# A change to a kernel

A Trainium2 kernel in raw Bass for eight cores. Each change is traced through the code before it is run; then its result is given, and at the end why.

## The inputs

From the reference program:

~~~python
D_MODEL = 1024
BATCH = 8
SEQ = 4096
DEPTH = 2
RET_HEADS = 4
RET_HEAD_DIM = D_MODEL // RET_HEADS
RET_WIDTH = RET_HEADS * RET_HEAD_DIM
RET_CHUNK = 128
ROPE_BASE = 10000.0
CONV_CH = D_MODEL
CONV_K = 3
SWA_HEAD_DIM = 64
SWA_Q_HEADS = D_MODEL // SWA_HEAD_DIM
SWA_KV_HEADS = SWA_Q_HEADS // 8
SWA_WIDTH = SWA_Q_HEADS * SWA_HEAD_DIM
SWA_WINDOW = 128
SWA_BLOCK = 128
N_BRANCH = 3
D_FF = 2816
MACARON_WEIGHT = 0.5
N_MOD = 9
EPS = 1e-6
RET_COLS = 4 * RET_WIDTH
CONV_COLS = 3 * CONV_CH
SWA_COLS = (SWA_Q_HEADS + 2 * SWA_KV_HEADS) * SWA_HEAD_DIM
GATE_COLS = N_BRANCH * D_MODEL
OFF_CONV = RET_COLS
OFF_SWA = OFF_CONV + CONV_COLS
OFF_GATE = OFF_SWA + SWA_COLS
IN_COLS = OFF_GATE + GATE_COLS
kernel_name = 'hybrid_retention_shortconv_swa_macaron'
def setup_inputs(seed: int = 0) -> dict:
    key = jax.random.key(seed)
    ks = jax.random.split(key, 24)
    f32 = jnp.float32
    def nrm(k, shape, scale):
        return jax.random.normal(k, shape, f32) * scale
    def gain(k, shape):
        return 1.0 + 0.05 * jax.random.normal(k, shape, f32)
    Dm = D_MODEL
    return {
        'x': nrm(ks[0], (BATCH, SEQ, Dm), 1.0),
        'c': nrm(ks[1], (BATCH, Dm), 1.0),
        'ada_w': nrm(ks[2], (DEPTH, Dm, N_MOD * Dm), 0.5 * Dm ** -0.5),
        'ada_b': nrm(ks[3], (DEPTH, N_MOD * Dm), 0.02),
        'ffn1_norm': gain(ks[4], (DEPTH, Dm)),
        'ffn1_w1': nrm(ks[5], (DEPTH, Dm, D_FF), Dm ** -0.5),
        'ffn1_w3': nrm(ks[6], (DEPTH, Dm, D_FF), Dm ** -0.5),
        'ffn1_w2': nrm(ks[7], (DEPTH, D_FF, Dm), D_FF ** -0.5),
        'mix_norm': gain(ks[8], (DEPTH, Dm)),
        'w_in': nrm(ks[9], (DEPTH, Dm, IN_COLS), Dm ** -0.5),
        'conv_w': nrm(ks[10], (DEPTH, CONV_K, CONV_CH), CONV_K ** -0.5),
        'swa_sinks': nrm(ks[11], (DEPTH, SWA_Q_HEADS), 1.0),
        'p_ret': nrm(ks[12], (DEPTH, RET_WIDTH, Dm), RET_WIDTH ** -0.5),
        'p_conv': nrm(ks[13], (DEPTH, CONV_CH, Dm), CONV_CH ** -0.5),
        'p_swa': nrm(ks[14], (DEPTH, SWA_WIDTH, Dm), SWA_WIDTH ** -0.5),
        'w_out': nrm(ks[15], (DEPTH, Dm, Dm), Dm ** -0.5),
        'ffn2_norm': gain(ks[16], (DEPTH, Dm)),
        'ffn2_w1': nrm(ks[17], (DEPTH, Dm, D_FF), Dm ** -0.5),
        'ffn2_w3': nrm(ks[18], (DEPTH, Dm, D_FF), Dm ** -0.5),
        'ffn2_w2': nrm(ks[19], (DEPTH, D_FF, Dm), D_FF ** -0.5),
        'final_norm': gain(ks[20], (Dm,)),
    }
~~~

## The kernel

This version passes the check below. Parts that the changes do not touch are left out, as marked.

~~~python
import contextlib
import numpy as np
import concourse.bass as bass
import concourse.mybir as mybir
from concourse.bass_utils import run_bass_kernel_spmd
F32 = mybir.dt.float32
BF16 = mybir.dt.bfloat16
I32 = mybir.dt.int32
AF = mybir.ActivationFunctionType
ALU = mybir.AluOpType
AX = mybir.AxisListType
D = 1024
SEQ = 4096
NCORE = 8
DEPTH = 2
TT = 512
DFF = 2816
NBLK = DFF // 128
RET_H = 4
EPS = 1e-6
IN_COLS = 11520
OFF_CONV = 4096
OFF_SWA = OFF_CONV + 3072
OFF_GATE = OFF_SWA + 1280
NW = 6
NTF = 11
NTB = 8
NCF = 521
NCB = 512
U_ADA = 36
U_F13 = 22
U_F2 = 16
U_IN = 45
U_P = 16
class Sched:
    ENGS = ("pe", "act", "dve", "pool", "sp")
    HOP = 0.15
    def __init__(self, nc):
        self.nc = nc
        self.ops = {e: [] for e in self.ENGS}
        self.last_w = {}
        self.readers = {}
        self.chan_n = {}
        self.chan_last = {}
        self.clk = dict.fromkeys(self.ENGS, 0.0)
        self.dma_clk = 0.0
        self.fin = {}
        self.made = {}
        self.busy = {}
        self.pe_us = 0.0
    def _collect(self, reads, writes):
        deps = {}
        for r in reads:
            t = self.last_w.get(r)
            assert t is not None, r
            deps[t] = True
        for w in writes:
            t = self.last_w.get(w)
            if t is not None and t not in deps:
# ... lines 60 to 63 left out
        return deps
    def _commit(self, token, key, reads, writes, end):
        self.fin[token] = end
        for r in reads:
            self.readers.setdefault(r, {})[key] = token
            self.busy[r] = max(self.busy.get(r, 0.0), end)
        for w in writes:
            self.last_w[w] = token
            self.readers[w] = {}
            self.made[w] = end
            self.busy[w] = end
    def op(self, eng, fn, reads=(), writes=(), us=0.0):
        deps = self._collect(reads, writes)
        idx = len(self.ops[eng])
        token = ("c", eng, idx)
        self.ops[eng].append(dict(fn=fn, deps=deps, kind="c"))
        start = max([self.clk[eng]] + [self.fin[t] + (self.HOP if t[0] == "d" or t[1] != eng else 0.0) for t in deps])
        self.clk[eng] = start + us
        if eng == "pe":
            self.pe_us += us
        self._commit(token, eng, reads, writes, start + us)
        return token
    def dma(self, q, fn, reads=(), writes=(), chan=None, nbytes=0):
        deps = self._collect(reads, writes)
        prev = self.chan_last.get(chan)
        if prev is not None:
            deps.setdefault(prev, True)
        k = self.chan_n.get(chan, 0) + 1
        self.chan_n[chan] = k
        token = ("d", chan, k)
        self.chan_last[chan] = token
        self.ops[q].append(dict(fn=fn, deps=deps, kind="d", chan=chan))
        start = max([self.clk[q]] + [self.fin[t] + self.HOP for t in deps])
        self.clk[q] = start + (0.6 if q == "pool" else 0.1)
        self.dma_clk = max(self.dma_clk, start + 1.0) + nbytes / 300e3
        self._commit(token, ("d", chan), reads, writes, self.dma_clk + 1.0)
        return token
    def emit(self, final_tokens=()):
        nc = self.nc
        need = {e: set() for e in self.ENGS}
        for e in self.ENGS:
            for o in self.ops[e]:
                for t, raw in o["deps"].items():
                    if t[0] == "c":
                        if t[1] == e and e == "pe":
                            continue
                        need[t[1]].add(t[2])
        for t in final_tokens:
            if t[0] == "c":
                need[t[1]].add(t[2])
# ... lines 114 to 121 left out
        sem_e = {e: es.enter_context(nc.semaphore("s_" + e)) for e in ("pe", "act", "dve", "pool")}
        sem_c = {ch: es.enter_context(nc.semaphore("d_%d" % i)) for i, ch in enumerate(self.chan_n)}
        handles = {"pe": nc.tensor, "act": nc.scalar, "dve": nc.vector, "pool": nc.gpsimd, "sp": nc.sync}
        self.nwaits = 0
        def run_stream(e, extra_final=False):
            h = handles[e]
            known = {}
            for i, o in enumerate(self.ops[e]):
# ... lines 130 to 144 left out
                if o["kind"] == "d":
                    ins.then_inc(sem_c[o["chan"]], 16)
                elif (e, i) in vals:
                    ins.then_inc(sem_e[e], 1)
# ... lines 149 to 156 left out
            def _(x):
                run_stream("sp", extra_final=True)
            @block.tensor
            def _(x):
                run_stream("pe")
            @block.scalar
            def _(x):
                run_stream("act")
            @block.vector
            def _(x):
                run_stream("dve")
            @block.gpsimd
            def _(x):
                run_stream("pool")
        es.close()
def _pack_stationary(W, col_chunks, rowperm=None):
    if rowperm is not None:
        W = W[rowperm]
    out = np.empty((len(col_chunks), 128, 8, 128), np.float32)
    Wr = W.reshape(8, 128, W.shape[1])
    for c, cols in enumerate(col_chunks):
        if isinstance(cols, slice):
            blk = Wr[:, :, cols]
        else:
            blk = Wr[:, :, cols]
        out[c] = blk.transpose(1, 0, 2)
    return out
def _pair_units(chunks):
    n2 = chunks.shape[0]
    assert n2 % 2 == 0
    u = chunks.reshape(n2 // 2, 2, 128, 8, 128).transpose(0, 2, 1, 3, 4)
    return u.reshape(n2 // 2 * 128, 2048)
def _sl(a, n=128):
    return slice(a, a + n)
def _swa_q_cols(c):
    return np.concatenate([OFF_SWA + c * 64 + np.arange(64), OFF_SWA + (c + 8) * 64 + np.arange(64)])
_SWA_ROWPERM = np.array([(kc + 8 * (p // 64)) * 64 + p % 64 for kc in range(8) for p in range(128)])
def _layer_units_in(w_in):
    units = []
    for hd in range(RET_H):
        base = hd * 256
# ... lines 198 to 205 left out
    for c2 in range(4):
        ch = _pack_stationary(w_in, [_sl(OFF_CONV + (2 * c2) * 128), _sl(OFF_CONV + (2 * c2 + 1) * 128)])
        units.append(_pair_units(ch))
    for c2 in range(4):
# ... lines 210 to 214 left out
        for c2 in range(4):
# ... lines 216 to 219 left out
    return u
def _sq_units(W, rowperm=None):
    ch = _pack_stationary(W, [_sl(c * 128) for c in range(8)], rowperm)
    return _pair_units(ch)
def _ffn13_units(w1, w3):
    a = w1.reshape(8, 128, NBLK, 128).transpose(2, 1, 0, 3)
    b = w3.reshape(8, 128, NBLK, 128).transpose(2, 1, 0, 3)
    u = np.stack([a, b], axis=2)
    return np.ascontiguousarray(u).reshape(NBLK * 128, 2048)
def _ffn2_units(w2):
    a = w2.reshape(NBLK, 128, 8, 128).transpose(2, 1, 0, 3)
    a = a.reshape(8, 128, 2, 11, 128).transpose(0, 2, 1, 3, 4)
    return np.ascontiguousarray(a).reshape(16 * 128, 1408)
def _ada_units(ada_w):
    ch = ada_w.reshape(8, 128, 72, 128).transpose(2, 1, 0, 3)
    return _pair_units(np.ascontiguousarray(ch))
def _fm(v):
    return np.ascontiguousarray(v.reshape(-1, 128).T)
def _const_tables(seq):
    h = np.arange(RET_H, dtype=np.float64)
    gam = 1.0 - np.exp2(-5.0 - h)
    i = np.arange(128, dtype=np.float64)
    rel = i[None, :] - i[:, None]
    intra = np.where(rel[None] >= 0, gam[:, None, None] ** -(i[None, :, None] + 1.0), 0.0)
    xi = gam[None, :] ** (i[:, None] + 1.0)
    zeta = gam[None, :] ** (127.0 - i[:, None])
    cd = [float(np.float32(g ** 128)) for g in gam]
    cF = np.zeros((128, NCF), np.float32)
    cF[:, 0:512] = intra.transpose(1, 0, 2).reshape(128, 512)
    cF[:, 512] = EPS
    cF[:, 513:517] = zeta
    cF[:, 517:521] = 4.0 * EPS / (xi * xi)
    cB = np.zeros((128, NCB), np.float32)
    cB[:, 0:128] = np.eye(128)
    cB[:, 128:256] = 1.0
    j = np.arange(128)[:, None]
    ii = np.arange(128)[None, :]
    cB[:, 256:384] = j > ii
    cB[:, 384:512] = j <= ii
    inv = np.power(np.float32(10000.0), -np.linspace(0.0, 1.0, 128, dtype=np.float32)).astype(np.float32)
    ang = (np.arange(seq, dtype=np.float32)[:, None] * inv[None, :]).astype(np.float32)
    rope = np.stack([np.cos(ang.astype(np.float64)).T, np.sin(ang.astype(np.float64)).T], axis=1).astype(np.float32)
    return cF, cB, np.ascontiguousarray(rope), cd
class Bufs:
    def __init__(self, S, kind, tiles):
        self.S, self.kind, self.tiles = S, kind, tiles
        self.idle = list(range(len(tiles)))
    def get(self):
        i = min(self.idle, key=lambda j: self.S.busy.get((self.kind, j), 0.0))
        self.idle.remove(i)
        return self.tiles[i], (self.kind, i)
    def put(self, *keys):
        for k in keys:
            assert k[0] == self.kind and k[1] not in self.idle
            self.idle.append(k[1])
def together(S, *streams):
    live = [[g, 0.0] for g in streams]
    while live:
        now = S.clk["pe"]
        e = min(live, key=lambda x: max(x[1], now))
        try:
            e[1] = next(e[0])
        except StopIteration:
            live.remove(e)
        if live:
            yield min(x[1] for x in live)
def in_turn(*streams):
    for g in streams:
        yield from g
def side_by_side(S, *streams):
    live = [[g, 0.0, 0.0, total] for g, total in streams]
    while live:
        now = S.clk["pe"]
        ready = [x for x in live if x[1] <= now]
        e = min(ready, key=lambda x: x[2] / x[3]) if ready else min(live, key=lambda x: x[1])
        before = S.pe_us
        try:
            e[1] = next(e[0])
        except StopIteration:
            live.remove(e)
        e[2] += S.pe_us - before
def build_program(seq=SEQ, depth=DEPTH):
    ntiles = seq // TT
    L = depth
    cd = _const_tables(128)[3]
    nc = bass.Bass("TRN2", target_bir_lowering=False, dynamic_dma_scratch_size=4096)
    xT = nc.dram_tensor("xT", [128, 8, seq], F32, kind="ExternalInput").ap()
    cTd = nc.dram_tensor("cT", [128, 8], F32, kind="ExternalInput").ap()
    vecsd = nc.dram_tensor("vecs", [128, L * 128 + 8], F32, kind="ExternalInput").ap()
    cFd = nc.dram_tensor("cF", [128, NCF], F32, kind="ExternalInput").ap()
    cBd = nc.dram_tensor("cB", [128, NCB], F32, kind="ExternalInput").ap()
    roped = nc.dram_tensor("rope", [128, 2, seq], F32, kind="ExternalInput").ap()
    w_ada = nc.dram_tensor("w_ada", [L * U_ADA * 128, 2048], F32, kind="ExternalInput").ap()
    w_f13 = nc.dram_tensor("w_f13", [L * 2 * U_F13 * 128, 2048], F32, kind="ExternalInput").ap()
    w_f2 = nc.dram_tensor("w_f2", [L * 2 * U_F2 * 128, 1408], F32, kind="ExternalInput").ap()
    w_in = nc.dram_tensor("w_in", [L * U_IN * 128, 2048], F32, kind="ExternalInput").ap()
    w_p = nc.dram_tensor("w_p", [L * U_P * 128, 2048], F32, kind="ExternalInput").ap()
    b_f13 = nc.dram_tensor("b_f13", [L * 2 * U_F13 * 128, 2048], BF16, kind="Internal").ap()
    b_f2 = nc.dram_tensor("b_f2", [L * 2 * U_F2 * 128, 1408], BF16, kind="Internal").ap()
    b_in = nc.dram_tensor("b_in", [L * U_IN * 128, 2048], BF16, kind="Internal").ap()
    b_p = nc.dram_tensor("b_p", [L * U_P * 128, 2048], BF16, kind="Internal").ap()
    W13, W2, WIN, WP = ("f13", w_f13, b_f13), ("f2", w_f2, b_f2), ("in", w_in, b_in), ("p", w_p, b_p)
    oT = nc.dram_tensor("oT", [128, 8, seq], F32, kind="ExternalOutput").ap()
    S = Sched(nc)
    A = nc.alloc_sbuf_tensor
    hT = [A("hT%d" % i, [128, 8, TT], F32) for i in range(2)]
    uT = [A("uT%d" % i, [128, 8, TT], BF16) for i in range(2)]
    act = A("act", [128, NBLK, TT], BF16)
    ya = A("ya", [128, 8, TT], BF16)
    yb = A("yb", [128, 8, TT], BF16)
    yc = A("yc", [128, 8, TT], BF16)
    qk = A("qk", [128, 8, TT], BF16)
    gS = [A("gS%d" % i, [128, 2, TT], BF16) for i in range(2)]
    vtok = [A("vtok%d" % i, [128, 4, 256], BF16) for i in range(2)]
    ktok = [A("ktok%d" % i, [128, 4, 256], BF16) for i in range(2)]
# ... lines 335 to 338 left out
    ropeS = A("ropeS", [128, 2, TT], F32)
# ... lines 340 to 363 left out
    PS = Bufs(S, "ps", [nc.alloc_psum_tensor("ps%d" % i, [128, 512], F32) for i in range(8)])
    TF = Bufs(S, "tf", [A("tF%d" % i, [128, TT], F32) for i in range(NTF)])
    TB = Bufs(S, "tb", [A("tB%d" % i, [128, TT], BF16) for i in range(NTB)])
    WB = Bufs(S, "wb", [A("wb%d" % i, [128, 2048], BF16) for i in range(NW)])
    def rdy(*keys):
        return max(S.made.get(k, 0.0) for k in keys)
    def mm(out, lhsT, rhs, start, stop, reads, writes, n=512):
        S.op("pe", lambda: nc.tensor.matmul(out, lhsT=lhsT, rhs=rhs, start=start, stop=stop), reads, writes, max(n, 64) / 2400 + 0.003)
    def tpose(out, in_, reads, writes):
        S.op("pe", lambda: nc.tensor.transpose(out=out, in_=in_, identity=ident), reads, writes, 0.065)
    def actv(out, in_, func, reads, writes, n=512, **kw):
        S.op("act", lambda: nc.scalar.activation(out=out, in_=in_, func=func, **kw), reads, writes, 0.2 + n / 1200)
    def tt(out, a, b, op, reads, writes, n=512, eng="dve"):
        h = nc.vector if eng == "dve" else nc.gpsimd
        S.op(eng, lambda: h.tensor_tensor(out=out, in0=a, in1=b, op=op), reads, writes, 0.16 + n / 960 if eng == "dve" else 0.3 + n / 500)
    def stt(out, a, s, b, op0, op1, reads, writes, n=512):
        S.op("dve", lambda: nc.vector.scalar_tensor_tensor(out=out, in0=a, scalar=s, in1=b, op0=op0, op1=op1), reads, writes, 0.2 + n / 960)
    def ts(out, a, s1, s2, op0, op1, reads, writes, n=8):
        kw = {} if s2 is None else dict(op1=op1)
        S.op("dve", lambda: nc.vector.tensor_scalar(out=out, in0=a, scalar1=s1, scalar2=s2, op0=op0, **kw), reads, writes, 0.1 + n / 960)
    def pcopy(out, in_, reads, writes, n=8):
        S.op("pool", lambda: nc.gpsimd.tensor_copy(out, in_), reads, writes, 0.2 + n / 900)
    unwritten = []
    cached = set()
    def write_back(leave):
        while len(unwritten) > leave:
            src, sk, dst, dk, nb = unwritten.pop(0)
            S.dma("sp", lambda src=src, dst=dst: nc.sync.dma_start(out=dst, in_=src), [sk], [dk], ("back", sk[1]), nb)
    def wload(W, unit, ncols=2048, keep=True):
        name, wide, half = W
        t, k = WB.get()
        while any(u[1] == k for u in unwritten):
            write_back(len(unwritten) - 1)
        r0 = unit * 128
        dk = ("dram", name, unit)
        if dk in cached:
            src = half[r0:r0 + 128, 0:ncols]
            S.dma("sp", lambda: nc.sync.dma_start(out=t[:, 0:ncols], in_=src), [dk], [k], ("wb", k[1]), 256 * ncols)
        else:
            src = wide[r0:r0 + 128, 0:ncols]
            S.dma("pool", lambda: nc.gpsimd.dma_start(out=t[:, 0:ncols], in_=src), [], [k], ("cast", k[1]), 512 * ncols)
            if keep:
                cached.add(dk)
                unwritten.append((t[:, 0:ncols], k, half[r0:r0 + 128, 0:ncols], dk, 256 * ncols))
        write_back(2)
        return t, k
    def proj(w, wk, o, rhs, rkeys, p, pk):
        for kc in range(8):
            mm(p[:], w[:, (o * 8 + kc) * 128:(o * 8 + kc + 1) * 128], rhs(kc), kc == 0, kc == 7, [wk, rkeys[kc]], [pk])
    S.dma("sp", lambda: nc.sync.dma_start(out=cF[:], in_=cFd), [], ["cF"], "c0", 4)
    S.dma("sp", lambda: nc.sync.dma_start(out=vecs[:], in_=vecsd), [], ["vecs"], "c1", 4)
    S.dma("sp", lambda: nc.sync.dma_start(out=cT[:], in_=cTd), [], ["cT"], "c2", 4)
    S.dma("pool", lambda: nc.gpsimd.dma_start(out=cB[:], in_=cBd), [], ["cB"], "c3", 4)
    actv(ctan[:], cT[:], AF.Tanh, ["cT"], ["ctan"], 8, scale=0.5)
    stt(ctan[:], ctan[:], 1.0, cT[:], ALU.add, ALU.mult, ["ctan", "cT"], ["ctan"], 8)
    ts(cact[:], ctan[:], 0.5, None, ALU.mult, ALU.bypass, ["ctan"], ["cact"])
    S.op("dve", lambda: nc.vector.memset(S32[:], 0.0), [], [("S32", i) for i in range(L * RET_H)], 4.5)
    S.op("dve", lambda: nc.vector.memset(convst[:], 0.0), [], [("cst", i) for i in range(L * 8)], 0.1)
    for l in range(L):
        S.op("dve", lambda l=l: nc.vector.memset(skT[l][:], 0.0), [], [("skT", l)], 0.8)
        S.op("dve", lambda l=l: nc.vector.memset(svt[l][:], 0.0), [], [("svt", l)], 0.8)
        actv(es[:, l, :], vecs[:, l * 128 + 120:l * 128 + 128], AF.Exp, ["vecs"], [("es", l)], 8)
    def ada(l, vectors):
        vb = l * 128
        for m in vectors:
            p, pk = PS.get()
            for u in range(4 * m, 4 * m + 4):
                w, wk = wload(("ada", w_ada, None), l * U_ADA + u, keep=False)
                for o in range(2):
                    for kc in range(8):
                        oc = 2 * u + o - 8 * m
                        mm(p[:, oc:oc + 1], w[:, (o * 8 + kc) * 128:(o * 8 + kc + 1) * 128], cact[:, kc:kc + 1], kc == 0, kc == 7, [wk, "cact"], [pk], 64)
                WB.put(wk)
                if u < 4 * m + 3:
                    yield 0.0
            tt(modv[:, l, 8 * m:8 * m + 8], p[:, 0:8], vecs[:, vb + 8 * m:vb + 8 * m + 8], ALU.add, [pk, "vecs"], [("mod", l, m)], 8)
            PS.put(pk)
            if m in (1, 4, 7):
                dst, nv = {1: (0, 72), 4: (2, 80), 7: (3, 88)}[m]
                stt(der[:, l, dst, :], modv[:, l, 8 * m:8 * m + 8], 1.0, vecs[:, vb + nv:vb + nv + 8], ALU.add, ALU.mult, [("mod", l, m), "vecs"], [("der", l, dst)], 8)
            elif m in (2, 5, 8):
                dst, f = {2: (1, 0.25), 5: (5, 0.5), 8: (4, 0.25)}[m]
                ts(der[:, l, dst, :], modv[:, l, 8 * m:8 * m + 8], f, None, ALU.mult, ALU.bypass, [("mod", l, m)], [("der", l, dst)])
            yield 0.0
    class Squares:
        def __init__(self, par):
            self.par, self.acc = par, None
        def add(self, kc):
            h, hk = hT[self.par][:, kc, :], ("h", self.par, kc)
            if kc == 0:
                self.acc = TF.get()
                actv(self.acc[0][:], h, AF.Square, [hk], [self.acc[1]])
            elif kc < 7:
                q, qk_ = TF.get()
                actv(q[:], h, AF.Square, [hk], [qk_])
                a, ak = self.acc
                if kc == 6:
                    self.accb = TB.get()
                    tt(self.accb[0][:], a[:], q[:], ALU.add, [ak, qk_], [self.accb[1]], eng="pool")
                    TF.put(ak)
                else:
                    tt(a[:], a[:], q[:], ALU.add, [ak, qk_], [ak], eng="pool")
                TF.put(qk_)
            else:
                self.last = TB.get()
                actv(self.last[0][:], h, AF.Square, [hk], [self.last[1]])
        def rstd(self):
            p, pk = PS.get()
            mm(p[:], ones_b128, self.accb[0][:], True, False, ["cB", self.accb[1]], [pk])
            mm(p[:], ones_b128, self.last[0][:], False, True, ["cB", self.last[1]], [pk])
            TB.put(self.accb[1], self.last[1])
            r, rk = TF.get()
            actv(r[:], p[:], AF.Ln, [pk, "cF"], [rk], scale=1.0 / D, bias=eps_ap)
            PS.put(pk)
            actv(r[:], r[:], AF.Exp, [rk], [rk], scale=-0.5)
            return r, rk
    def norm_to_u(sq, l, a_idx, sh_idx):
        par = sq.par
        yield rdy(sq.accb[1], sq.last[1])
        r, rk = sq.rstd()
        for kc in range(8):
            n, nk = TF.get()
            stt(n[:], hT[par][:, kc, :], der[:, l, a_idx, kc:kc + 1], r[:], ALU.mult, ALU.mult, [("h", par, kc), rk, ("der", l, a_idx)], [nk])
            actv(uT[par][:, kc, :], n[:], AF.Identity, [nk, ("mod", l, sh_idx)], [("u", par, kc)], bias=modv[:, l, 8 * sh_idx + kc:8 * sh_idx + kc + 1], scale=1.0)
            TF.put(nk)
        TF.put(rk)
    def u_of(par):
        return (lambda kc: uT[par][:, kc, :]), [("u", par, kc) for kc in range(8)]
    def ffn(par, l, which, gs_idx):
        rhs, uk = u_of(par)
        for blk in range(NBLK):
            yield rdy(uk[7]) - 1.5 if blk == 0 else 0.0
            w, wk = wload(W13, (l * 2 + which) * U_F13 + blk)
            pA, ak = PS.get()
            pB, bk = PS.get()
            proj(w, wk, 0, rhs, uk, pA, ak)
            proj(w, wk, 1, rhs, uk, pB, bk)
            WB.put(wk)
            t, tk = TF.get()
            actv(t[:], pA[:], AF.Tanh, [ak], [tk], scale=0.5)
            stt(t[:], t[:], 1.0, pA[:], ALU.add, ALU.mult, [tk, ak], [tk])
            tt(act[:, blk, :], pB[:], t[:], ALU.mult, [bk, tk], [("act", blk)])
            PS.put(ak, bk)
            TF.put(tk)
        sq = Squares(par)
        for oc in range(8):
            for half in range(2):
                yield rdy(("act", 21)) - 1.0 if oc == 0 and half == 1 else 0.0
                if half == 0:
                    pC, ck = PS.get()
                w, wk = wload(W2, (l * 2 + which) * U_F2 + oc * 2 + half, 1408)
                for j in range(11):
                    blk = half * 11 + j
                    mm(pC[:], w[:, j * 128:(j + 1) * 128], act[:, blk, :], blk == 0, blk == NBLK - 1, [wk, ("act", blk)], [ck])
                WB.put(wk)
            stt(hT[par][:, oc, :], pC[:], der[:, l, gs_idx, oc:oc + 1], hT[par][:, oc, :], ALU.mult, ALU.add, [ck, ("der", l, gs_idx), ("h", par, oc)], [("h", par, oc)])
            PS.put(ck)
            sq.add(oc)
        return sq
    def rope(pq, dst, dk, scale):
        t = [TF.get() for _ in range(4)]
        for (x, xk), src, tab in zip(t, (0, 1, 1, 0), (0, 1, 0, 1)):
            p, pk = pq[src]
            if scale is None:
                tt(x[:], p[:], ropeS[:, tab, :], ALU.mult, [pk, "rope"], [xk])
            else:
                stt(x[:], p[:], scale, ropeS[:, tab, :], ALU.mult, ALU.mult, [pk, "rope"], [xk])
        tt(dst[:, 0, :], t[0][0][:], t[1][0][:], ALU.subtract, [t[0][1], t[1][1]], [dk[0]])
        tt(dst[:, 1, :], t[2][0][:], t[3][0][:], ALU.add, [t[2][1], t[3][1]], [dk[1]])
        TF.put(*(x[1] for x in t))
    def ret_views(hd):
        s = hd % 2
        q, qkk = qk[:, 2 * s:2 * s + 2, :], [("qk", 2 * s), ("qk", 2 * s + 1)]
        k, kk = qk[:, 4 + 2 * s:6 + 2 * s, :], [("qk", 4 + 2 * s), ("qk", 5 + 2 * s)]
        return s, q, qkk, k, kk
    def ret_proj(par, l, hd):
        rhs, uk = u_of(par)
        s, q, qkk, k, kk = ret_views(hd)
        base = l * U_IN + hd * 4
        for part, (dst, dk, sc) in enumerate(((q, qkk, None), (k, kk, 1.0 / 16.0))):
            yield rdy(uk[7]) - 1.5
            w, wk = wload(WIN, base + part)
            pq = [PS.get(), PS.get()]
            for dc in range(2):
                proj(w, wk, dc, rhs, uk, *pq[dc])
            WB.put(wk)
            rope(pq, dst, dk, sc)
            PS.put(pq[0][1], pq[1][1])
        yield 0.0
        w, wk = wload(WIN, base + 3)
        for c2 in range(2):
            p, pk = PS.get()
            for cc in range(2):
                ch = 2 * c2 + cc
                for kc in range(8):
                    mm(p[:, cc * 256:(cc + 1) * 256], uT[par][:, kc, ch * 128:(ch + 1) * 128], w[:, kc * 256:(kc + 1) * 256], kc == 0, kc == 7, [wk, uk[kc]], [pk], 256)
            actv(vtok[s][:, 2 * c2:2 * c2 + 2, :], p[:], AF.Copy, [pk], [("vtok", s)])
            PS.put(pk)
        WB.put(wk)
        yield rdy(*kk)
        p, pk = PS.get()
        pb = p[:].bitcast(BF16)
        for ch in range(4):
            for dc in range(2):
                tpose(pb[:, ch * 256 + dc * 128:ch * 256 + (dc + 1) * 128], k[:, dc, ch * 128:(ch + 1) * 128], [kk[dc], "cB"], [pk])
        actv(ktok[s][:], pb, AF.Copy, [pk, "cF"], [("ktok", s)], 1024, scale=zeta(hd))
        PS.put(pk)
        yield 0.0
        w, wk = wload(WIN, base + 2)
        for dc in range(2):
            p, pk = PS.get()
            proj(w, wk, dc, rhs, uk, p, pk)
            t, tk = TF.get()
            actv(t[:], p[:], AF.Tanh, [pk], [tk], scale=0.5)
            stt(gS[s][:, dc, :], t[:], 1.0, p[:], ALU.add, ALU.mult, [tk, pk], [("gS", s)])
            PS.put(pk)
            TF.put(tk)
# ... lines 581 to 605 left out
        for c2 in range(2):
# ... lines 607 to 637 left out
    def retention(par, l):
        yield from ret_proj(par, l, 0)
        for hd in range(RET_H):
            if hd + 1 < RET_H:
                yield from together(S, ret_recur(l, hd), ret_proj(par, l, hd + 1))
            else:
                yield from ret_recur(l, hd)
    def conv(par, l):
        rhs, uk = u_of(par)
        vb = l * 128 + 96
        for c in range(8):
            yield rdy(uk[7]) - 1.5
            w, wk = wload(WIN, l * U_IN + 16 + c)
            pc, pck = PS.get()
            px, pxk = PS.get()
            proj(w, wk, 0, rhs, uk, pc, pck)
            proj(w, wk, 1, rhs, uk, px, pxk)
            WB.put(wk)
            a, ak = TF.get()
            actv(a[:], pc[:], AF.Copy, [pck], [ak])
            PS.put(pck)
            z, zk, ck = zb[c % 2], ("zb", c % 2), ("cst", l * 8 + c)
            pcopy(z[:, 0:2], convst[:, l * 8 + c, :], [ck], [zk])
            tt(z[:, 2:TT + 2], px[:], a[:], ALU.mult, [pxk, ak], [zk])
            PS.put(pxk)
            pcopy(convst[:, l * 8 + c, :], z[:, TT:TT + 2], [zk], [ck])
            actv(a[:], z[:, 0:TT], AF.Copy, [zk, "vecs"], [ak], scale=vecs[:, vb + c:vb + c + 1])
            for j in (1, 2):
                stt(a[:], z[:, j:TT + j], vecs[:, vb + 8 * j + c:vb + 8 * j + 1 + c], a[:], ALU.mult, ALU.add, [zk, "vecs", ak], [ak])
            yield 0.0
            if c % 2 == 0:
                wb_, wbk = wload(WIN, l * U_IN + 24 + c // 2)
            p, pk = PS.get()
            proj(wb_, wbk, c % 2, rhs, uk, p, pk)
            if c % 2 == 1:
                WB.put(wbk)
            tt(yb[:, c, :], p[:], a[:], ALU.mult, [pk, ak], [("yb", c)])
            PS.put(pk)
            TF.put(ak)
    def swa(par, l, t):
        rhs, uk = u_of(par)
        base = l * U_IN + 28
        for c2 in range(4):
            yield rdy(uk[7]) - 1.5
            w, wk = wload(WIN, base + c2)
            for o in range(2):
                p, pk = PS.get()
                proj(w, wk, o, rhs, uk, p, pk)
                actv(yc[:, 2 * c2 + o, :], p[:], AF.Copy, [pk], [("yc", 2 * c2 + o, n) for n in range(4)], scale=0.125)
                PS.put(pk)
            WB.put(wk)
        yield 0.0
        w, wk = wload(WIN, base + 4)
        p, pk = PS.get()
        proj(w, wk, 0, rhs, uk, p, pk)
        actv(skT[l][:, 128:128 + TT], p[:], AF.Copy, [pk], [("skT", l)])
        PS.put(pk)
        p, pk = PS.get()
        for ch in range(4):
            for kc in range(8):
                mm(p[:, ch * 128:(ch + 1) * 128], uT[par][:, kc, ch * 128:(ch + 1) * 128], w[:, (8 + kc) * 128:(9 + kc) * 128], kc == 0, kc == 7, [wk, uk[kc]], [pk], 160)
        WB.put(wk)
        actv(svt[l][:, 1:5, :], p[:], AF.Copy, [pk], [("svt", l)])
        PS.put(pk)
        for n in range(4):
# ... lines 703 to 705 left out
            for hg in range(2):
# ... lines 707 to 709 left out
                P = {}
# ... lines 711 to 738 left out
            for hg in range(2):
                o, ok = pO[hg]
                tt(yc[:, 4 * hg:4 * hg + 4, tok], o[:].rearrange("p (a b) -> p a b", a=4), den[:, hg, :].rearrange("p (a b) -> p a b", a=4), ALU.mult, [ok, ("den", hg)], [("yc", 4 * hg + i, n) for i in range(4)])
                PS.put(ok)
        pcopy(skT[l][:, 0:128], skT[l][:, TT:TT + 128], [("skT", l)], [("skT", l)], 128)
        pcopy(svt[l][:, 0, :], svt[l][:, 4, :], [("svt", l)], [("svt", l)], 128)
    def merge(par, l):
        rhs, uk = u_of(par)
        ys = ((ya, [[("ya", c)] for c in range(8)]), (yb, [[("yb", c)] for c in range(8)]), (yc, [[("yc", c, n) for n in range(4)] for c in range(8)]))
        for oc2 in range(4):
            m = [None, None]
            for b in range(3):
                wg, wgk = wload(WIN, l * U_IN + 33 + b * 4 + oc2)
                wp, wpk = wload(WP, l * U_P + b * 4 + oc2)
                y, yk = ys[b]
                for o in range(2):
                    oc = 2 * oc2 + o
                    yield rdy(*(k for c in yk for k in c)) - 1.7 if oc2 == 0 else 0.0
                    pg, pgk = PS.get()
                    pp, ppk = PS.get()
                    proj(wg, wgk, o, rhs, uk, pg, pgk)
                    for kc in range(8):
                        mm(pp[:], wp[:, (o * 8 + kc) * 128:(o * 8 + kc + 1) * 128], y[:, kc, :], kc == 0, kc == 7, [wpk] + yk[kc], [ppk])
                    x, xk = TF.get()
                    actv(x[:], pg[:], AF.Tanh, [pgk], [xk], scale=0.5)
                    PS.put(pgk)
                    stt(x[:], x[:], 1.0, pp[:], ALU.add, ALU.mult, [xk, ppk], [xk])
                    PS.put(ppk)
                    if b == 0:
                        m[o] = (x, xk)
                    elif b == 1:
                        tt(m[o][0][:], m[o][0][:], x[:], ALU.add, [m[o][1], xk], [m[o][1]], eng="pool")
                        TF.put(xk)
                    else:
                        tt(qk[:, oc, :], m[o][0][:], x[:], ALU.add, [m[o][1], xk], [("qk", oc)])
                        TF.put(xk, m[o][1])
                WB.put(wgk, wpk)
        sq = Squares(par)
        for oc in range(8):
            yield rdy(("qk", 7)) - 1.5 if oc == 0 else 0.0
            if oc % 2 == 0:
                w, wk = wload(WP, l * U_P + 12 + oc // 2)
            p, pk = PS.get()
            proj(w, wk, oc % 2, lambda kc: qk[:, kc, :], [("qk", kc) for kc in range(8)], p, pk)
            if oc % 2 == 1:
                WB.put(wk)
            stt(hT[par][:, oc, :], p[:], der[:, l, 5, oc:oc + 1], hT[par][:, oc, :], ALU.mult, ALU.add, [pk, ("der", l, 5), ("h", par, oc)], [("h", par, oc)])
            PS.put(pk)
            sq.add(oc)
        return sq
    last_sq = [None, None]
    out_tokens = []
    def mixer(par, l, t):
        S.dma("pool", lambda: nc.gpsimd.dma_start(out=ropeS[:], in_=roped[:, :, t * TT:(t + 1) * TT]), [], ["rope"], "rope", 512 * 1024)
        yield from together(S, retention(par, l), swa(par, l, t), conv(par, l))
        last_sq[par] = yield from merge(par, l)
    def load_x(par, t):
        sq = Squares(par)
        for half in range(2):
            ks = slice(4 * half, 4 * half + 4)
            S.dma("pool", lambda ks=ks: nc.gpsimd.dma_start(out=hT[par][:, ks, :], in_=xT[:, ks, t * TT:(t + 1) * TT]), [], [("h", par, kc) for kc in range(4 * half, 4 * half + 4)], ("x", par, half), 1024 * 1024)
        yield rdy(("h", par, 3))
        for kc in range(8):
            sq.add(kc)
        return sq
    def store(par, t):
        sq = last_sq[par]
        yield rdy(sq.accb[1], sq.last[1])
        r, rk = sq.rstd()
        of = act[:, 0:16, :].rearrange("p a b -> p (a b)").bitcast(F32)
        for kc in range(8):
            stt(of[:, kc * TT:(kc + 1) * TT], hT[par][:, kc, :], vecs[:, L * 128 + kc:L * 128 + kc + 1], r[:], ALU.mult, ALU.mult, [("h", par, kc), rk, "vecs"], [("act", 2 * kc), ("act", 2 * kc + 1)])
        TF.put(rk)
        out_tokens.append(S.dma("sp", lambda: nc.sync.dma_start(out=oT[:, :, t * TT:(t + 1) * TT], in_=of.rearrange("p (a b) -> p a b", a=8)), [("act", i) for i in range(16)], [], "o", 2048 * 1024))
    def first_ffn(par, t):
        sq = yield from load_x(par, t)
        yield from norm_to_u(sq, 0, 0, 0)
        sq = yield from ffn(par, 0, 0, 1)
        yield from norm_to_u(sq, 0, 2, 3)
    def between(par, l):
        yield from norm_to_u(last_sq[par], l, 3, 6)
        sq = yield from ffn(par, l, 1, 4)
        if l + 1 < L:
            yield from norm_to_u(sq, l + 1, 0, 0)
            sq = yield from ffn(par, l + 1, 0, 1)
            yield from norm_to_u(sq, l + 1, 2, 3)
        else:
            last_sq[par] = sq
    def last_ffn(par, t):
        yield from between(par, L - 1)
        yield from store(par, t)
        if t + 2 < ntiles:
            yield from first_ffn(par, t + 2)
    order = [(t + i, l) for t in range(0, ntiles, 2) for l in range(L) for i in range(2) if t + i < ntiles]
    def beside(i):
        t = order[i][0]
        other = 1 - t % 2
        if i == 0:
            return first_ffn(other, 1) if ntiles > 1 else None
        pt, pl = order[i - 1]
        if pt % 2 != other:
            return None
        return last_ffn(other, pt) if pl == L - 1 else between(other, pl)
    def drain(g):
        for _ in g:
            pass
    drain(ada(0, (1, 0)))
    side_by_side(S, (first_ffn(0, 0), 130.0), (ada(0, (2, 4, 3, 5)), 24.0))
    extra = {0: in_turn(ada(0, (7, 6, 8)), ada(1, (1, 0))), 1: ada(1, (2, 4, 3, 5)), 2: ada(1, (7, 6, 8))}
    for i, (t, l) in enumerate(order):
        streams = [(mixer(t % 2, l, t), 265.0), (beside(i), 118.0 if i == 0 else 236.0)]
        if i in extra:
            streams.append((extra[i], 24.0))
        side_by_side(S, *streams)
    t = order[-1][0]
    drain(last_ffn(t % 2, t))
    write_back(0)
    S.emit(final_tokens=out_tokens)
    return nc, S
def prepare_inputs(inputs, seq=SEQ, depth=DEPTH, ncore=NCORE):
    f = lambda k: np.asarray(inputs[k], dtype=np.float32)
    x = f("x")
    c = f("c")
    cF, cB, rope, _ = _const_tables(seq)
    L = depth
    w_ada = np.concatenate([_ada_units(f("ada_w")[l]) for l in range(L)], axis=0)
    w_f13 = np.concatenate([_ffn13_units(f(a)[l], f(b)[l]) for l in range(L) for (a, b) in (("ffn1_w1", "ffn1_w3"), ("ffn2_w1", "ffn2_w3"))], axis=0)
    w_f2 = np.concatenate([_ffn2_units(f(a)[l]) for l in range(L) for a in ("ffn1_w2", "ffn2_w2")], axis=0)
    w_in = np.concatenate([_layer_units_in(f("w_in")[l]) for l in range(L)], axis=0)
    w_p = np.concatenate([np.concatenate([_sq_units(f("p_ret")[l]), _sq_units(f("p_conv")[l]), _sq_units(f("p_swa")[l], _SWA_ROWPERM),
                                          _sq_units(f("w_out")[l])], axis=0) for l in range(L)], axis=0)
    vecs = np.zeros((128, L * 128 + 8), np.float32)
    for l in range(L):
        vb = l * 128
        vecs[:, vb:vb + 72] = _fm(f("ada_b")[l])
        vecs[:, vb + 72:vb + 80] = _fm(f("ffn1_norm")[l])
        vecs[:, vb + 80:vb + 88] = _fm(f("mix_norm")[l])
        vecs[:, vb + 88:vb + 96] = _fm(f("ffn2_norm")[l])
        cw = f("conv_w")[l]
        for j in range(3):
            vecs[:, vb + 96 + j * 8:vb + 104 + j * 8] = _fm(cw[j])
        sk = f("swa_sinks")[l]
        for cc in range(8):
            vecs[0:64, vb + 120 + cc] = sk[cc]
            vecs[64:128, vb + 120 + cc] = sk[cc + 8]
    vecs[:, L * 128:L * 128 + 8] = _fm(f("final_norm"))
    shared = dict(vecs=vecs, cF=cF, cB=cB, rope=rope, w_ada=w_ada, w_f13=w_f13, w_f2=w_f2, w_in=w_in, w_p=w_p)
    in_maps = []
    for b in range(ncore):
        m = dict(shared)
        m["xT"] = np.ascontiguousarray(x[b, :seq].T.reshape(8, 128, seq).transpose(1, 0, 2))
        m["cT"] = _fm(c[b])
        in_maps.append(m)
    return in_maps
def kernel(**inputs):
    in_maps = prepare_inputs(inputs)
    nc, _ = build_program()
    res = run_bass_kernel_spmd(nc, in_maps, core_ids=list(range(NCORE)))
    out = np.empty((NCORE, SEQ, D), np.float32)
    for b in range(NCORE):
        o = np.asarray(res.results[b]["oT"])
        out[b] = o.transpose(2, 1, 0).reshape(SEQ, D)
    return out
~~~

## The check

Each version is built for the chip and then run in the instruction-level simulator with its race detector on. The run must end, and the outputs must be finite and agree with the reference within bounds. A version can fail by a data race, a semaphore race, a deadlock, NaN or inf, wrong values, a read of memory that it has not written, or a refusal by the build. The simulator fills memory that was never written with NaN and refuses most reads of bytes that still belong to an earlier tile. The race detector takes semaphore waits and drains, with what follows from them, as order. Queue order serves between TensorE's matmuls and transposes, except in the row-tile case below; on another engine it does not order a compute instruction's write after an earlier compute instruction's read, whatever the distance. It also counts as data races, when nothing orders them, two engines on one PSUM bank and 32-partition quadrant, reads included; two matmuls from different row tiles of one tiling mode into one bank and quadrant; and two Pool instructions in which different Q7 cores both read or both write the same 16 partitions, the cores being counted from each operand's start partition. A wait on an engine's compute instruction covers its earlier compute instructions. Most reads of SBUF or PSUM bytes last written under another tensor's name are refused, padding included.

## Change 1, to the kernel above

~~~diff
--- before.py
+++ after.py
@@ -25,6 +25,7 @@
 NW = 6
 NTF = 11
 NTB = 8
+AHEAD = 16
 NCF = 521
 NCB = 512
 U_ADA = 36
@@ -43,7 +44,7 @@
         self.chan_n = {}
         self.chan_last = {}
         self.clk = dict.fromkeys(self.ENGS, 0.0)
-        self.dma_clk = 0.0
+        self.dma_clk = dict.fromkeys(self.ENGS, 0.0)
         self.fin = {}
         self.made = {}
         self.busy = {}
@@ -94,9 +95,9 @@
         self.chan_last[chan] = token
         self.ops[q].append(dict(fn=fn, deps=deps, kind="d", chan=chan))
         start = max([self.clk[q]] + [self.fin[t] + self.HOP for t in deps])
-        self.clk[q] = start + (0.6 if q == "pool" else 0.1)
-        self.dma_clk = max(self.dma_clk, start + 1.0) + nbytes / 300e3
-        self._commit(token, ("d", chan), reads, writes, self.dma_clk + 1.0)
+        self.clk[q] = start + {"pool": 0.6, "act": 0.6, "sp": 1.7}[q]
+        self.dma_clk[q] = max(self.dma_clk[q], start + 1.0) + nbytes / 300e3
+        self._commit(token, ("d", chan), reads, writes, self.dma_clk[q] + 1.0)
         return token
     def emit(self, final_tokens=()):
         nc = self.nc
@@ -298,7 +299,7 @@
         except StopIteration:
             live.remove(e)
         e[2] += S.pe_us - before
-def build_program(seq=SEQ, depth=DEPTH):
+def emit_program(plan, seq, depth):
     ntiles = seq // TT
     L = depth
     cd = _const_tables(128)[3]
@@ -314,11 +315,12 @@
     w_f2 = nc.dram_tensor("w_f2", [L * 2 * U_F2 * 128, 1408], F32, kind="ExternalInput").ap()
     w_in = nc.dram_tensor("w_in", [L * U_IN * 128, 2048], F32, kind="ExternalInput").ap()
     w_p = nc.dram_tensor("w_p", [L * U_P * 128, 2048], F32, kind="ExternalInput").ap()
+    b_ada = nc.dram_tensor("b_ada", [L * U_ADA * 128, 2048], BF16, kind="Internal").ap()
     b_f13 = nc.dram_tensor("b_f13", [L * 2 * U_F13 * 128, 2048], BF16, kind="Internal").ap()
     b_f2 = nc.dram_tensor("b_f2", [L * 2 * U_F2 * 128, 1408], BF16, kind="Internal").ap()
     b_in = nc.dram_tensor("b_in", [L * U_IN * 128, 2048], BF16, kind="Internal").ap()
     b_p = nc.dram_tensor("b_p", [L * U_P * 128, 2048], BF16, kind="Internal").ap()
-    W13, W2, WIN, WP = ("f13", w_f13, b_f13), ("f2", w_f2, b_f2), ("in", w_in, b_in), ("p", w_p, b_p)
+    weights = {"ada": (w_ada, b_ada), "f13": (w_f13, b_f13), "f2": (w_f2, b_f2), "in": (w_in, b_in), "p": (w_p, b_p)}
     oT = nc.dram_tensor("oT", [128, 8, seq], F32, kind="ExternalOutput").ap()
     S = Sched(nc)
     A = nc.alloc_sbuf_tensor
@@ -383,29 +385,33 @@
         S.op("dve", lambda: nc.vector.tensor_scalar(out=out, in0=a, scalar1=s1, scalar2=s2, op0=op0, **kw), reads, writes, 0.1 + n / 960)
     def pcopy(out, in_, reads, writes, n=8):
         S.op("pool", lambda: nc.gpsimd.tensor_copy(out, in_), reads, writes, 0.2 + n / 900)
-    unwritten = []
-    cached = set()
-    def write_back(leave):
-        while len(unwritten) > leave:
-            src, sk, dst, dk, nb = unwritten.pop(0)
-            S.dma("sp", lambda src=src, dst=dst: nc.sync.dma_start(out=dst, in_=src), [sk], [dk], ("back", sk[1]), nb)
-    def wload(W, unit, ncols=2048, keep=True):
-        name, wide, half = W
+    order = []
+    seen = set()
+    cast = {}
+    def cast_to(n):
+        while len(cast) < min(n, len(plan)):
+            name, unit, ncols = plan[len(cast)]
+            wide, half = weights[name]
+            r0 = unit * 128
+            chan = ("cast", len(cast) % AHEAD)
+            S.dma("pool", lambda half=half, wide=wide, r0=r0, ncols=ncols: nc.gpsimd.dma_start(out=half[r0:r0 + 128, 0:ncols], in_=wide[r0:r0 + 128, 0:ncols]), [], [("dram", name, unit)], chan, 512 * ncols)
+            cast[name, unit] = len(cast)
+    def wload(name, unit, ncols=2048, direct=False):
         t, k = WB.get()
-        while any(u[1] == k for u in unwritten):
-            write_back(len(unwritten) - 1)
+        wide, half = weights[name]
         r0 = unit * 128
-        dk = ("dram", name, unit)
-        if dk in cached:
-            src = half[r0:r0 + 128, 0:ncols]
-            S.dma("sp", lambda: nc.sync.dma_start(out=t[:, 0:ncols], in_=src), [dk], [k], ("wb", k[1]), 256 * ncols)
-        else:
-            src = wide[r0:r0 + 128, 0:ncols]
-            S.dma("pool", lambda: nc.gpsimd.dma_start(out=t[:, 0:ncols], in_=src), [], [k], ("cast", k[1]), 512 * ncols)
-            if keep:
-                cached.add(dk)
-                unwritten.append((t[:, 0:ncols], k, half[r0:r0 + 128, 0:ncols], dk, 256 * ncols))
-        write_back(2)
+        if direct:
+            S.dma("pool", lambda: nc.gpsimd.dma_start(out=t[:, 0:ncols], in_=wide[r0:r0 + 128, 0:ncols]), [], [k], ("wide", k[1]), 512 * ncols)
+            return t, k
+        if (name, unit) not in seen:
+            seen.add((name, unit))
+            order.append((name, unit, ncols))
+            if plan is None:
+                S.dma("pool", lambda: None, [], [("dram", name, unit)], "plan")
+            else:
+                cast_to(plan.index((name, unit, ncols)) + 1)
+                cast_to(len(order) + AHEAD)
+        S.dma("sp", lambda: nc.sync.dma_start(out=t[:, 0:ncols], in_=half[r0:r0 + 128, 0:ncols]), [("dram", name, unit)], [k], ("wb", k[1]), 256 * ncols)
         return t, k
     def proj(w, wk, o, rhs, rkeys, p, pk):
         for kc in range(8):
@@ -423,12 +429,12 @@
         S.op("dve", lambda l=l: nc.vector.memset(skT[l][:], 0.0), [], [("skT", l)], 0.8)
         S.op("dve", lambda l=l: nc.vector.memset(svt[l][:], 0.0), [], [("svt", l)], 0.8)
         actv(es[:, l, :], vecs[:, l * 128 + 120:l * 128 + 128], AF.Exp, ["vecs"], [("es", l)], 8)
-    def ada(l, vectors):
+    def ada(l, vectors, direct=False):
         vb = l * 128
         for m in vectors:
             p, pk = PS.get()
             for u in range(4 * m, 4 * m + 4):
-                w, wk = wload(("ada", w_ada, None), l * U_ADA + u, keep=False)
+                w, wk = wload("ada", l * U_ADA + u, direct=direct)
                 for o in range(2):
                     for kc in range(8):
                         oc = 2 * u + o - 8 * m
@@ -493,7 +499,7 @@
         rhs, uk = u_of(par)
         for blk in range(NBLK):
             yield rdy(uk[7]) - 1.5 if blk == 0 else 0.0
-            w, wk = wload(W13, (l * 2 + which) * U_F13 + blk)
+            w, wk = wload("f13", (l * 2 + which) * U_F13 + blk)
             pA, ak = PS.get()
             pB, bk = PS.get()
             proj(w, wk, 0, rhs, uk, pA, ak)
@@ -511,7 +517,7 @@
                 yield rdy(("act", 21)) - 1.0 if oc == 0 and half == 1 else 0.0
                 if half == 0:
                     pC, ck = PS.get()
-                w, wk = wload(W2, (l * 2 + which) * U_F2 + oc * 2 + half, 1408)
+                w, wk = wload("f2", (l * 2 + which) * U_F2 + oc * 2 + half, 1408)
                 for j in range(11):
                     blk = half * 11 + j
                     mm(pC[:], w[:, j * 128:(j + 1) * 128], act[:, blk, :], blk == 0, blk == NBLK - 1, [wk, ("act", blk)], [ck])
@@ -542,7 +548,7 @@
         base = l * U_IN + hd * 4
         for part, (dst, dk, sc) in enumerate(((q, qkk, None), (k, kk, 1.0 / 16.0))):
             yield rdy(uk[7]) - 1.5
-            w, wk = wload(WIN, base + part)
+            w, wk = wload("in", base + part)
             pq = [PS.get(), PS.get()]
             for dc in range(2):
                 proj(w, wk, dc, rhs, uk, *pq[dc])
@@ -550,7 +556,7 @@
             rope(pq, dst, dk, sc)
             PS.put(pq[0][1], pq[1][1])
         yield 0.0
-        w, wk = wload(WIN, base + 3)
+        w, wk = wload("in", base + 3)
         for c2 in range(2):
             p, pk = PS.get()
             for cc in range(2):
@@ -569,7 +575,7 @@
         actv(ktok[s][:], pb, AF.Copy, [pk, "cF"], [("ktok", s)], 1024, scale=zeta(hd))
         PS.put(pk)
         yield 0.0
-        w, wk = wload(WIN, base + 2)
+        w, wk = wload("in", base + 2)
         for dc in range(2):
             p, pk = PS.get()
             proj(w, wk, dc, rhs, uk, p, pk)
@@ -647,7 +653,7 @@
         vb = l * 128 + 96
         for c in range(8):
             yield rdy(uk[7]) - 1.5
-            w, wk = wload(WIN, l * U_IN + 16 + c)
+            w, wk = wload("in", l * U_IN + 16 + c)
             pc, pck = PS.get()
             px, pxk = PS.get()
             proj(w, wk, 0, rhs, uk, pc, pck)
@@ -666,7 +672,7 @@
                 stt(a[:], z[:, j:TT + j], vecs[:, vb + 8 * j + c:vb + 8 * j + 1 + c], a[:], ALU.mult, ALU.add, [zk, "vecs", ak], [ak])
             yield 0.0
             if c % 2 == 0:
-                wb_, wbk = wload(WIN, l * U_IN + 24 + c // 2)
+                wb_, wbk = wload("in", l * U_IN + 24 + c // 2)
             p, pk = PS.get()
             proj(wb_, wbk, c % 2, rhs, uk, p, pk)
             if c % 2 == 1:
@@ -679,7 +685,7 @@
         base = l * U_IN + 28
         for c2 in range(4):
             yield rdy(uk[7]) - 1.5
-            w, wk = wload(WIN, base + c2)
+            w, wk = wload("in", base + c2)
             for o in range(2):
                 p, pk = PS.get()
                 proj(w, wk, o, rhs, uk, p, pk)
@@ -687,7 +693,7 @@
                 PS.put(pk)
             WB.put(wk)
         yield 0.0
-        w, wk = wload(WIN, base + 4)
+        w, wk = wload("in", base + 4)
         p, pk = PS.get()
         proj(w, wk, 0, rhs, uk, p, pk)
         actv(skT[l][:, 128:128 + TT], p[:], AF.Copy, [pk], [("skT", l)])
@@ -748,8 +754,8 @@
         for oc2 in range(4):
             m = [None, None]
             for b in range(3):
-                wg, wgk = wload(WIN, l * U_IN + 33 + b * 4 + oc2)
-                wp, wpk = wload(WP, l * U_P + b * 4 + oc2)
+                wg, wgk = wload("in", l * U_IN + 33 + b * 4 + oc2)
+                wp, wpk = wload("p", l * U_P + b * 4 + oc2)
                 y, yk = ys[b]
                 for o in range(2):
                     oc = 2 * oc2 + o
@@ -777,7 +783,7 @@
         for oc in range(8):
             yield rdy(("qk", 7)) - 1.5 if oc == 0 else 0.0
             if oc % 2 == 0:
-                w, wk = wload(WP, l * U_P + 12 + oc // 2)
+                w, wk = wload("p", l * U_P + 12 + oc // 2)
             p, pk = PS.get()
             proj(w, wk, oc % 2, lambda kc: qk[:, kc, :], [("qk", kc) for kc in range(8)], p, pk)
             if oc % 2 == 1:
@@ -789,14 +795,14 @@
     last_sq = [None, None]
     out_tokens = []
     def mixer(par, l, t):
-        S.dma("pool", lambda: nc.gpsimd.dma_start(out=ropeS[:], in_=roped[:, :, t * TT:(t + 1) * TT]), [], ["rope"], "rope", 512 * 1024)
+        S.dma("sp", lambda: nc.sync.dma_start(out=ropeS[:], in_=roped[:, :, t * TT:(t + 1) * TT]), [], ["rope"], "rope", 512 * 1024)
         yield from together(S, retention(par, l), swa(par, l, t), conv(par, l))
         last_sq[par] = yield from merge(par, l)
     def load_x(par, t):
         sq = Squares(par)
         for half in range(2):
             ks = slice(4 * half, 4 * half + 4)
-            S.dma("pool", lambda ks=ks: nc.gpsimd.dma_start(out=hT[par][:, ks, :], in_=xT[:, ks, t * TT:(t + 1) * TT]), [], [("h", par, kc) for kc in range(4 * half, 4 * half + 4)], ("x", par, half), 1024 * 1024)
+            S.dma("act", lambda ks=ks: nc.scalar.dma_start(out=hT[par][:, ks, :], in_=xT[:, ks, t * TT:(t + 1) * TT]), [], [("h", par, kc) for kc in range(4 * half, 4 * half + 4)], ("x", par, half), 1024 * 1024)
         yield rdy(("h", par, 3))
         for kc in range(8):
             sq.add(kc)
@@ -809,7 +815,8 @@
         for kc in range(8):
             stt(of[:, kc * TT:(kc + 1) * TT], hT[par][:, kc, :], vecs[:, L * 128 + kc:L * 128 + kc + 1], r[:], ALU.mult, ALU.mult, [("h", par, kc), rk, "vecs"], [("act", 2 * kc), ("act", 2 * kc + 1)])
         TF.put(rk)
-        out_tokens.append(S.dma("sp", lambda: nc.sync.dma_start(out=oT[:, :, t * TT:(t + 1) * TT], in_=of.rearrange("p (a b) -> p a b", a=8)), [("act", i) for i in range(16)], [], "o", 2048 * 1024))
+        yield rdy(("act", 15)) + 0.5
+        out_tokens.append(S.dma("act", lambda: nc.scalar.dma_start(out=oT[:, :, t * TT:(t + 1) * TT], in_=of.rearrange("p (a b) -> p a b", a=8)), [("act", i) for i in range(16)], [], "o", 2048 * 1024))
     def first_ffn(par, t):
         sq = yield from load_x(par, t)
         yield from norm_to_u(sq, 0, 0, 0)
@@ -829,32 +836,35 @@
         yield from store(par, t)
         if t + 2 < ntiles:
             yield from first_ffn(par, t + 2)
-    order = [(t + i, l) for t in range(0, ntiles, 2) for l in range(L) for i in range(2) if t + i < ntiles]
+    rounds = [(t + i, l) for t in range(0, ntiles, 2) for l in range(L) for i in range(2) if t + i < ntiles]
     def beside(i):
-        t = order[i][0]
+        t = rounds[i][0]
         other = 1 - t % 2
         if i == 0:
             return first_ffn(other, 1) if ntiles > 1 else None
-        pt, pl = order[i - 1]
+        pt, pl = rounds[i - 1]
         if pt % 2 != other:
             return None
         return last_ffn(other, pt) if pl == L - 1 else between(other, pl)
     def drain(g):
         for _ in g:
             pass
-    drain(ada(0, (1, 0)))
-    side_by_side(S, (first_ffn(0, 0), 130.0), (ada(0, (2, 4, 3, 5)), 24.0))
+    drain(ada(0, (1, 0), True))
+    side_by_side(S, (first_ffn(0, 0), 130.0), (ada(0, (2, 4, 3, 5), True), 24.0))
     extra = {0: in_turn(ada(0, (7, 6, 8)), ada(1, (1, 0))), 1: ada(1, (2, 4, 3, 5)), 2: ada(1, (7, 6, 8))}
-    for i, (t, l) in enumerate(order):
+    for i, (t, l) in enumerate(rounds):
         streams = [(mixer(t % 2, l, t), 265.0), (beside(i), 118.0 if i == 0 else 236.0)]
         if i in extra:
             streams.append((extra[i], 24.0))
         side_by_side(S, *streams)
-    t = order[-1][0]
+    t = rounds[-1][0]
     drain(last_ffn(t % 2, t))
-    write_back(0)
-    S.emit(final_tokens=out_tokens)
-    return nc, S
+    if plan is not None:
+        S.emit(final_tokens=out_tokens)
+    return nc, S, order
+def build_program(seq=SEQ, depth=DEPTH):
+    plan = emit_program(None, seq, depth)[2]
+    return emit_program(plan, seq, depth)[:2]
 def prepare_inputs(inputs, seq=SEQ, depth=DEPTH, ncore=NCORE):
     f = lambda k: np.asarray(inputs[k], dtype=np.float32)
     x = f("x")
~~~

### Trace

1. The diff, in order.
 - `AHEAD = 16` is new. `dma_clk` becomes one float per queue, and `clk[q]` rises by 0.6, 0.6 or 1.7.
 - `build_program` becomes `emit_program(plan, seq, depth)`; a DRAM tensor `b_ada` and a `weights` dict replace the W tuples.
 - `write_back`, `unwritten` and `cached` go. `order`, `seen`, `cast`, `cast_to` and a new `wload` arrive, with channels `("cast", n % 16)`, `("wide", slot)` and `("wb", slot)`.
 - `ada` takes `direct`, and every `wload` call is renamed.
 - `ropeS` is loaded from SP; `hT` loads and the `oT` store move to ACT, and the store gains a yield.
 - The round list becomes `rounds`. `build_program` runs `emit_program` twice.

2. Scheduler clocks. `self.dma_clk[q]` has keys for all of ENGS, and the literal dict has pool, act and sp. Every `S.dma` call uses one of those three. The clocks steer interleaving and, through `S.busy`, which idle buffer `Bufs.get` picks; DMA tokens come from `chan_n`, and the waits follow from the recorded dependencies, whatever order and slots the clocks pick. The arithmetic is legal for every queue.

3. The plan pass. With `plan is None`, `wload` calls `S.dma("pool", lambda: None, [], [("dram", name, unit)], "plan")`, then the SP load reads that key, so `assert t is not None` holds. The lambdas never run because `S.emit` is skipped, so the first `nc` receives no instruction. `[2]` is `order`. The second call creates a fresh `nc`, a fresh `Sched` and fresh buffers. Could a lambda bind to the old `nc`? Each closure belongs to its own call of `emit_program`, so no.

4. Does the second pass meet units in another order? It may, since PE clock readings differ. The set of (name, unit, ncols) is fixed by loops over blocks, heads and vectors, so `plan.index(...)` finds each one. First trip, index 0: `cast_to(1)` issues cast 0 on channel 0, then `cast_to(17)` issues casts 1 to 16, cast 16 reusing channel 0. Middle trip, where a unit at plan position 130 is met as the 121st: `cast_to(131)`, then `cast_to(137)`. Last trip: `min(n, len(plan))` stops the loop. `seen` keeps plan entries unique, so `len(cast)` rises by one each time and the loop ends. No unit is loaded before its cast is recorded.

5. Semaphores of the casts. Cast 16 takes token ("d", ("cast",0), 2) with a dependency on ("d", ("cast",0), 1) through `chan_last`. So Pool waits for 16 before issuing the DMA that climbs to 32. Can an SP wait for 16 be met by the second DMA's partial increments? The second is not issued until the first has its full 16, so intermediate values cannot be mistaken. This answers the Trainium skill's warning in its DMA page about two DMAs in flight sharing one semaphore: at most one is in flight per channel. With `wide` and `wb` the same chaining applies. Channels total 16 + 6 wide + 6 wb + 4 x + rope + o + 4 constants = 38, plus 4 engine semaphores, 42 in all.

6. DRAM order and content. The cast writes `half[r0:r0+128, 0:ncols]` and the SP load reads the same slice with dependency `("dram", name, unit)`, a read dependency, so SP waits for the full cast. For f2, ncols 1408 is the full width of `b_f2`. No unit is cast twice, and the wide inputs are never written. The ada units of vectors (0; 7, 6, 8) and of layer 1 go through `b_ada`, which has L * 36 * 128 rows; `("ada", unit)` is keyed apart from the others. The direct ones read `w_ada` itself. No byte of an Internal tensor is read unwritten.

7. Legality. A cast from F32 to BF16 needs GpSimd issue, and both casting forms use `nc.gpsimd`. DRAM to DRAM is an ordinary DMA. `ropeS`, `hT` and `oT` have equal dtypes on both sides (`of` is bitcast to F32), so HWDGE from SP and ACT is allowed. Does the descriptor ring with `dynamic_dma_scratch_size=4096` hold 16 casts? By the skill's figures a 128-row transfer costs about 9 descriptors per side per engine; 16 × 9 = 144 of 16 bytes is 2304 bytes, if the scratch is shared out so. The skill does not say how the builder divides it, so a small doubt stays. The x and rope loads have left that ring.

8. Slot reuse in WB. Slot s filled by `wide` from Pool, read by PE, then refilled by `wb` from SP: `_collect` (partly left out) is given `[k]` as a write and `readers` hold the PE token. PE itself waited for the wide load. The removed write-back was the only DMA reader of a slot, so its waits go together with its read.

9. The `hT` load from ACT. For tile t+2 it overwrites bytes last read by the store's stt on DVE, and earlier by ACT Squares. Does a same-engine write after read on ACT matter? The DMA depends on the last DVE reader, and that stt needed `rk`, made by ACT's Ln and Exp after the Squares. A wait on that DVE token therefore covers the ACT reads as well, whatever the unseen lines of `run_stream` do with own-engine tokens. `emit` excludes only PE's own tokens from `need`. The following Squares on ACT read ("h", par, kc) and wait on the x channel.

10. The store with its new yield. Between the eight stt writes into `act` and the DMA, other streams run. Who writes `act`? Printed code shows only `ffn` and `store`; both run in the single beside stream, which is suspended here. The mixer and ada streams do not touch it in printed lines. `TF.put(rk)` before the yield is safe, since its readers are recorded. The next `ffn` writes `act` after the DMA is recorded as a reader under ("d","o"), so DVE waits for the store. `out_tokens` are still waited for by SP at the end; all casts are covered because every planned unit is loaded by SP.

11. Rope from SP: it writes "rope" with DVE readers recorded, and channel "rope" has only SP as issuer. The lambda captures the parameter `t` of that generator, unchanged later. In `wload` the lambdas capture per-call locals; `cast_to` binds its loop values by defaults.

12. Deadlock? Every dependency points at an operation recorded earlier, and each queue keeps recording order; the casts ahead wait only for older casts. No cycle can form. Could changed interleaving exhaust a pool, making `min` fail on an empty list? WB held across yields: merge 2 or conv 1, plus one or two in transit, under 6. TF: two accumulators, two m, one conv tile and a rope's four, under 11. PS and TB depend partly on left-out lines of `ret_recur` and `swa`; those lines stand as before, though the timing that picks their interleaving has moved.

13. Weighing. No fault is met. The riskiest access is the SP read of `half` beside 16 outstanding casts; `[("dram", name, unit)]` as a read, with `chan_last` serialising each cast channel, closes it. Remaining doubt lies in pool exhaustion under new timing and in the descriptor ring. The forecast is a pass.

Verdict before the run: it passes the check (chance of passing: 88 in 100).

### Result

The version passed the check.

## Why change 1 passed

A near version failed with a data race:

~~~text
RaceCondition: Single-core race (core 0)
WRITE(b_f13) without proper synchronization with prior op WRITE(b_f13) that updates d_13 to 16, but this WRITE only waited on d_13 >= 0. Both are SDMA packets (numbered per (queue, engine) ring, over the whole run, in the order their producers registered them): prior is packets on SWDGE queue 0 (qPoolDynamic) engines 0,1,2,3,4,5,6,7,8,9,10,11,12,13,14,15 (#13 on engine 0); current is packets on SWDGE queue 0 (qPoolDynamic) engines 0,1,2,3,4,5,6,7,8,9,10,11,12,13,14,15 (#14 on engine 0): same ring (engine 0), but no packet from #13 up to (not including) #14 carries DMB or WB, and a bit on the l [cut]
[cut]
~~~

From that version to this one:

~~~diff
--- before.py
+++ after.py
@@ -395,5 +395,5 @@
             r0 = unit * 128
             chan = ("cast", len(cast) % AHEAD)
-            S.dma("pool", lambda: nc.gpsimd.dma_start(out=half[r0:r0 + 128, 0:ncols], in_=wide[r0:r0 + 128, 0:ncols]), [], [("dram", name, unit)], chan, 512 * ncols)
+            S.dma("pool", lambda half=half, wide=wide, r0=r0, ncols=ncols: nc.gpsimd.dma_start(out=half[r0:r0 + 128, 0:ncols], in_=wide[r0:r0 + 128, 0:ncols]), [], [("dram", name, unit)], chan, 512 * ncols)
             cast[name, unit] = len(cast)
     def wload(name, unit, ncols=2048, direct=False):
~~~

The place most likely to break is `cast_to`. It records DMAs as lambdas inside a `while` loop, and they are built only later, by `S.emit`. The defaults `half=half, wide=wide, r0=r0, ncols=ncols` freeze each trip's slice. Each cast therefore writes the rows that its key `("dram", name, unit)` names, and the SP load of that key waits for the right bytes. Casts on different channels need no mutual wait, because their rows are disjoint. Within a channel, `chan_last` chains them.

The near version had a plain `lambda:`. At emission, all casts recorded by one call saw the variables of that call's last trip. The first `cast_to(17)` records casts 1 to 16, so all sixteen would write the rows of plan entry 16. `_collect` saw sixteen different keys and ordered none of them. The message shows this: two writes of `b_f13` on `qPoolDynamic`, the second having "only waited on d_13 >= 0". The pair is likely casts 1 and 2. Entries 1 to 15 would also have been loaded uncast (not run). The deciding rule is Python's late binding, from the code. The message adds that the shared ring gives no order, which agrees with the Trainium skill's page on DMA bandwidth and descriptors.

The trace in hindsight. The forecast was right. Step 11 decided it with "`cast_to` binds its loop values by defaults", though in one clause and without working out what those defaults prevent. Step 6 supplies the matching slices and keys, and step 5 the chaining per channel. Recounted: 38 channels and 4 engine semaphores make 42; the first unit leads to casts 0 to 16; 16 × 9 × 16 bytes is 2304. Steps 5, 8 and 12 lean on the partly unseen `_collect`, `run_stream` and `ret_recur`, and the ring share in step 7 is a guess. The pass settles, for this build and simulator run, that no buffer pool ran empty and that the build accepted the casts; it settles nothing about the descriptor ring on a chip.

To carry over. When a change records DMAs as lambdas in a loop and builds them later, check that every loop variable used in the addresses is bound per trip. Dependency keys computed at recording time will not reveal that the emitted slices coincide.
